# A change to a kernel

A Trainium2 kernel in Tile. Each change is traced through the code before it is run; then its result is given, and at the end why.

## The inputs

From the reference program:

~~~python
D_MODEL = 1024
BATCH = 1
SEQ = 1024
DEPTH = 1
RET_HEADS = 4
RET_QK_DIM = 128
RET_V_DIM = 256
RET_CHUNK = 128
RET_QK_W = RET_HEADS * RET_QK_DIM
RET_V_W = RET_HEADS * RET_V_DIM
NA_HEADS = 8
NA_HEAD_DIM = 64
NA_W = NA_HEADS * NA_HEAD_DIM
GRID_W = 64
NA_WIN_ROWS = 8
NA_WIN_COLS = 16
NA_Q_BLOCK_COLS = 16
NA_K_BLOCK_COLS = 32
NA_REL_ROWS = 2 * NA_WIN_ROWS - 1
NA_REL_COLS = 2 * NA_WIN_COLS - 1
D_FF = 2816
RMS_EPS = 1e-6
ROPE_BASE = 10000.0
NEG_INF = -1e30
MIX_SPLITS = (RET_QK_W, RET_QK_W, RET_V_W, RET_V_W, NA_W, NA_W, NA_W, D_MODEL, D_MODEL)
MIX_IN_W = sum(MIX_SPLITS)
kernel_name = "hybrid_retention_natten_macaron_block"
_drawn_inputs = setup_inputs
def setup_inputs(seed: int = 0) -> dict:
    key = jax.random.key(seed)
    ks = jax.random.split(key, 20)
    f32 = jnp.float32
    def w(k, shape, fan_in):
        return jax.random.normal(k, (DEPTH,) + shape, f32) * (fan_in ** -0.5)
    def gain(k):
        return 1.0 + 0.05 * jax.random.normal(k, (DEPTH, D_MODEL), f32)
    gamma0 = 1.0 - 2.0 ** (-5.0 - np.arange(RET_HEADS, dtype=np.float32))
    logit0 = jnp.asarray(np.log(gamma0 / (1.0 - gamma0)), f32)
    return {
        "x": jax.random.normal(ks[0], (BATCH, SEQ, D_MODEL), f32),
        "ffn1_pre_norm": gain(ks[1]),
        "ffn1_w_in": w(ks[2], (D_MODEL, 2 * D_FF), D_MODEL),
        "ffn1_w_out": w(ks[3], (D_FF, D_MODEL), D_FF),
        "ffn1_post_norm": gain(ks[4]),
        "mix_pre_norm": gain(ks[5]),
        "w_mix_in": w(ks[6], (D_MODEL, MIX_IN_W), D_MODEL),
        "ret_decay_fwd": logit0[None] + 0.1 * jax.random.normal(ks[7], (DEPTH, RET_HEADS), f32),
        "ret_decay_bwd": logit0[None] + 0.1 * jax.random.normal(ks[8], (DEPTH, RET_HEADS), f32),
        "na_rel_bias": 0.02 * jax.random.normal(ks[9], (DEPTH, NA_HEADS, NA_REL_ROWS, NA_REL_COLS), f32),
        "w_ret_out": w(ks[10], (RET_V_W, D_MODEL), RET_V_W),
        "w_na_out": w(ks[11], (NA_W, D_MODEL), NA_W),
        "w_mix_out": w(ks[12], (D_MODEL, D_MODEL), D_MODEL),
        "mix_post_norm": gain(ks[13]),
        "ffn2_pre_norm": gain(ks[14]),
        "ffn2_w_in": w(ks[15], (D_MODEL, 2 * D_FF), D_MODEL),
        "ffn2_w_out": w(ks[16], (D_FF, D_MODEL), D_FF),
        "ffn2_post_norm": gain(ks[17]),
    }
def setup_inputs(seed=0):
    import zlib
    import numpy as np
    out = dict(_drawn_inputs(seed))
    spreads = {}
    factors = {'na_rel_bias': 8.0, 'ffn2_post_norm': 3.635}
    for name, (base, spread) in spreads.items():
        noise = np.random.default_rng([zlib.crc32(name.encode()), seed]).standard_normal(out[name].shape)
        drawn = base * np.exp(spread * noise) if base else spread * noise
        out[name] = __import__('jax').numpy.asarray(drawn.astype(out[name].dtype))
    for name, factor in factors.items():
        out[name] = (out[name] * factor).astype(out[name].dtype)
    return out
~~~

## The kernel

This version passes the check below.

~~~python
from contextlib import ExitStack
import numpy as np
import concourse.bass as bass
import concourse.tile as tile
from concourse import mybir
from concourse.masks import make_identity
from concourse._compat import with_exitstack
F32 = mybir.dt.float32
F32R = mybir.dt.float32r
AF = mybir.ActivationFunctionType
ALU = mybir.AluOpType
AX = mybir.AxisListType
PSUM = bass.MemoryType.PSUM
DRAM = bass.MemoryType.DRAM
P = 128
D = 1024
S = 1024
KT = D // P
TT = S // P
DFF = 2816
FT = DFF // P
EPS = 1e-6
RH = 4
NHP = 4
KEY_OFF = (0, 8, 24, 32)
RET_SCALE = 128 ** -0.5
class Core:
    def __init__(self, tc, const, wpool, psum, dram):
        self.tc, self.nc = tc, tc.nc
        self.const, self.wpool, self.psum, self.dram = const, wpool, psum, dram
        nc = self.nc
        self.ident = const.tile([P, P], F32, name="ident")
        make_identity(nc, self.ident)
        self.mhalf = const.tile([P, 8], F32, name="mhalf")
        nc.gpsimd.memset(self.mhalf, -0.5)
        self.small = None
    def split(self, h, l, src, scale=None):
        nc = self.nc
        hf = h.bitcast(F32)
        if scale is None:
            nc.scalar.copy(h, src)
            nc.vector.tensor_tensor(l, src, hf, ALU.subtract)
        else:
            nc.scalar.activation(h, src, AF.Copy, scale=scale)
            nc.vector.scalar_tensor_tensor(l, src, scale, hf, op0=ALU.mult, op1=ALU.subtract)
    def store(self, dst, src):
        self.nc.gpsimd.dma_start(dst, src)
    def raw(self, src, n=D):
        raw = self.wpool.tile([P, D], F32, tag="wraw", name="wraw", bufs=3)
        self.nc.sync.dma_start(raw[:, :n], src)
        return raw
    def piece(self, src):
        h = self.wpool.tile([P, 512], F32R, tag="wh", name="wh", bufs=8)
        l = self.wpool.tile([P, 512], F32R, tag="wl", name="wl", bufs=8)
        self.split(h, l, src)
        return h, l
    def load_w(self, src):
        raw = self.raw(src)
        return [self.piece(raw[:, b * 512:(b + 1) * 512]) for b in range(2)]
    def mm3(self, ps, a, b, start, stop):
        mm = self.nc.tensor.matmul
        mm(ps, a[0], b[0], start=start, stop=False)
        mm(ps, a[0], b[1], start=False, stop=False)
        mm(ps, a[1], b[0], start=False, stop=stop)
    def bank(self, tag="ps", bufs=6):
        return self.psum.tile([P, 512], F32, tag=tag, name=tag, bufs=bufs)
    def rstd(self, ms, n):
        r = self.small.tile([P, 8], F32, tag="rstd", name="rstd", bufs=4)
        self.nc.gpsimd.tensor_tensor(r[:, :n], ms, self.mhalf[:, :n], ALU.pow)
        return r
    def norm_T(self, x, gain, t, pool, put):
        nc = self.nc
        xn = pool.tile([P, D], F32, tag="tmp", name="tmp", bufs=3)
        ss = self.small.tile([P, 2], F32, tag="ss", name="ss", bufs=4)
        nc.scalar.activation(xn, x, AF.Square, scale=1.0 / 32.0, accum_out=ss[:, 0:1])
        nc.vector.tensor_scalar(ss[:, 1:2], ss[:, 0:1], EPS, None, ALU.add)
        r = self.rstd(ss[:, 1:2], 1)
        nc.vector.scalar_tensor_tensor(xn, x, r[:, 0:1], gain, op0=ALU.mult, op1=ALU.mult)
        for g in range(2):
            pt = self.bank("pt", 2)
            for j in range(4):
                k = 4 * g + j
                nc.tensor.transpose(pt[:, j * P:(j + 1) * P], xn[:, k * P:(k + 1) * P], self.ident)
            put(t, g, pt.rearrange("p (k t) -> p k t", k=4))
    def proj_T(self, w, xop, nk, bank, h):
        for k in range(nk):
            ks = slice((k % 4) * P, (k % 4 + 1) * P)
            self.mm3(bank, [p[:, ks] for p in w[k // 4]], xop(k, h), k == 0, k == nk - 1)
    def out_proj(self, nk, lhs, wload, done, tail=2):
        for toks in ((0, 1, 2), (3, 4, 5), (6, 7)):
            banks = {t: [self.bank() for _ in range(2)] for t in toks}
            def one(t, k, a, w):
                for b in range(2):
                    self.mm3(banks[t][b], a[t], w[b], k == 0, k == nk - 1)
            for k in range(nk - tail):
                w, a = wload(k), lhs(k, toks)
                for t in toks:
                    one(t, k, a, w)
            last = [(k, lhs(k, toks), wload(k)) for k in range(nk - tail, nk)]
            for t in toks:
                for k, a, w in last:
                    one(t, k, a, w)
                done(t, banks[t])
class Filler:
    def __init__(self, gen):
        self.gen, self.marks = gen, set()
    def step(self):
        m = next(self.gen, "end")
        if m == "end":
            return False
        if m is not None:
            self.marks.add(m)
        return True
    def __call__(self, n):
        for _ in range(n):
            if not self.step():
                return
    def until(self, mark):
        while mark not in self.marks:
            assert self.step()
    def drain(self):
        while self.step():
            pass
class Ep:
    def __init__(self, c, pool, post, pre, half, resid, dst, put):
        self.c, self.pool, self.half, self.resid, self.dst, self.put = c, pool, half, resid, dst, put
        nc = c.nc
        self.post = pool.tile([P, D], F32, tag="gpost", name="gpost", bufs=1)
        nc.sync.dma_start(self.post, post)
        self.pre = None
        if pre is not None:
            self.pre = pool.tile([P, D], F32, tag="gpre", name="gpre", bufs=1)
            nc.sync.dma_start(self.pre, pre)
    def __call__(self, t, banks):
        c, nc = self.c, self.c.nc
        y = self.pool.tile([P, D], F32, tag="tmp", name="tmp", bufs=3)
        x = self.pool.tile([P, D], F32, tag="epx", name="epx", bufs=2)
        nc.sync.dma_start(x, self.resid(t))
        ss = c.small.tile([P, 3], F32, tag="ss3", name="ss3", bufs=4)
        f = 4.0 if self.half else 1.0
        for b in range(2):
            nc.scalar.activation(y[:, b * 512:(b + 1) * 512], banks[b], AF.Square,
                                 scale=(1.0 / 16.0 if self.half else 1.0 / 32.0), accum_out=ss[:, b:b + 1])
        nc.vector.tensor_scalar(ss[:, 2:3], ss[:, 0:1], ss[:, 1:2], f * EPS, ALU.add, ALU.add)
        r = c.rstd(ss[:, 2:3], 1)
        for b in range(2):
            bs = slice(b * 512, (b + 1) * 512)
            nc.vector.scalar_tensor_tensor(y[:, bs], banks[b], r[:, 0:1], self.post[:, bs],
                                           op0=ALU.mult, op1=ALU.mult)
        (nc.gpsimd if t < 6 else nc.vector).tensor_tensor(x, y, x, ALU.add)
        c.store(self.dst(t), x)
        if self.pre is not None:
            c.norm_T(x, self.pre, t, self.pool, self.put)
def plain_put(c, xop):
    def put(t, g, pt):
        ts = slice(t * P, (t + 1) * P)
        c.split(xop[0][g][:, :, ts], xop[1][g][:, :, ts], pt)
    return put
class Winograd:
    NAMES = ("a11", "a12", "a22", "s1", "s2", "s3", "s4")
    def __init__(self, c, pool, tmp):
        self.c, self.tmp = c, tmp
        self.op = {n: [pool.tile([P, 4, 512], F32R, name=f"{n}{q}") for q in "hl"] for n in self.NAMES}
    def part(self, n, ts):
        return [q[:, :, ts] for q in self.op[n]]
    def put(self, t, g, pt):
        c, nc = self.c, self.c.nc
        ts = slice((t % 4) * P, (t % 4 + 1) * P)
        if t < 4:
            c.split(*self.part(("a11", "a12")[g], ts), pt)
            return
        def tmp():
            return self.tmp.tile([P, 4, P], F32, tag="cmb", name="cmb", bufs=4)
        h1, l1 = [q.bitcast(F32) for q in self.part("a11", ts)]
        h2, l2 = [q.bitcast(F32) for q in self.part("a12", ts)]
        if g == 0:
            self.a21, self.s3 = tmp(), tmp()
            nc.scalar.copy(self.a21, pt)
            eng = nc.gpsimd if t < 6 else nc.vector
            eng.tensor_tensor(self.s3, h1, self.a21, ALU.subtract)
            eng.tensor_tensor(self.s3, self.s3, l1, ALU.add)
            return
        a21, s3 = self.a21, self.s3
        c.split(*self.part("a22", ts), pt)
        nc.vector.tensor_tensor(a21, pt, a21, ALU.add)
        c.split(*self.part("s3", ts), s3)
        nc.vector.tensor_tensor(s3, pt, s3, ALU.subtract)
        c.split(*self.part("s1", ts), a21)
        c.split(*self.part("s2", ts), s3)
        eng = nc.gpsimd if t < 7 else nc.vector
        eng.tensor_tensor(s3, h2, s3, ALU.subtract)
        eng.tensor_tensor(s3, s3, l2, ALU.add)
        c.split(*self.part("s4", ts), s3)
def xslice(xop):
    def f(k, h):
        s = slice(h * 512, (h + 1) * 512)
        return xop[0][k // 4][:, k % 4, s], xop[1][k // 4][:, k % 4, s]
    return f
class FfnIn:
    LEAD = 3
    def __init__(self, c, w_in, x, gd):
        self.c, self.w_in, self.x, self.gd = c, w_in, x, gd
        self.begun = []
    def product(self, a, b):
        bank = self.c.bank()
        ah, al = self.x.op[a]
        b = self.c.piece(b)
        for k in range(4):
            self.c.mm3(bank, [p[:, k * P:(k + 1) * P] for p in b], (ah[:, k], al[:, k]), k == 0, k == 3)
        return bank
    def lead(self):
        gs = [self.c.raw(self.w_in[i]) for i in range(self.LEAD)]
        self.begun = [(self.product("a11", g[:, :512]), self.product("a12", g[:, 512:])) for g in gs]
    def run(self, pool):
        c, nc = self.c, self.c.nc
        tt = nc.vector.tensor_tensor
        def tmp(tag, bufs):
            return pool.tile([P, 512], F32, tag=tag, name=tag, bufs=bufs)
        for i in range(FT):
            g, u = c.raw(self.w_in[i]), c.raw(self.w_in[FT + i])
            b11, b21, b12, b22 = g[:, :512], g[:, 512:], u[:, :512], u[:, 512:]
            t1, t2, t3, t4 = (tmp(f"t{n}", 1) for n in range(1, 5))
            c1, u2, u3 = tmp("c1", 2), tmp("u2", 2), tmp("u3", 2)
            gt = pool.tile([P, S], F32, tag="gt", name="gt", bufs=2)
            g0, g1 = gt[:, :512], gt[:, 512:]
            p1 = self.begun[i][0] if i < self.LEAD else self.product("a11", b11)
            nc.scalar.copy(c1, p1)
            tt(t1, b12, b11, ALU.subtract)
            tt(t2, b22, t1, ALU.subtract)
            p6 = self.product("s2", t2)
            tt(u2, p6, c1, ALU.add)
            p2 = self.begun[i][1] if i < self.LEAD else self.product("a12", b21)
            tt(c1, p2, c1, ALU.add)
            nc.scalar.activation(c1, c1, AF.Silu)
            tt(t3, b22, b12, ALU.subtract)
            p7 = self.product("s3", t3)
            tt(u3, p7, u2, ALU.add)
            p5 = self.product("s1", t1)
            tt(g1, p5, u3, ALU.add)
            tt(u2, p5, u2, ALU.add)
            tt(t4, b21, t2, ALU.subtract)
            p4 = self.product("a22", t4)
            tt(u3, p4, u3, ALU.add)
            nc.scalar.activation(u3, u3, AF.Silu)
            p3 = self.product("s4", b22)
            tt(g0, p3, u2, ALU.add)
            tt(g0, c1, g0, ALU.mult)
            tt(g1, u3, g1, ALU.mult)
            c.store(self.gd[i], gt)
def stream(c, pool, src):
    def lhs(k, toks):
        n = len(toks) * P
        raw = pool.tile([P, 384], F32, tag="graw", name="graw", bufs=2)
        h = pool.tile([P, 384], F32R, tag="gh", name="gh", bufs=3)
        l = pool.tile([P, 384], F32R, tag="gl", name="gl", bufs=3)
        c.nc.sync.dma_start(raw[:, :n], src(k)[:, toks[0] * P:toks[0] * P + n])
        c.split(h[:, :n], l[:, :n], raw[:, :n])
        return {t: (h[:, j * P:(j + 1) * P], l[:, j * P:(j + 1) * P]) for j, t in enumerate(toks)}
    return lhs
def na_core(c, pool, hp, d, bias, fill):
    nc = c.nc
    raw = [pool.tile([P, S], F32, tag=f"{n}raw", name=f"{n}raw", bufs=1) for n in "qk"]
    op = []
    for j, n in enumerate("qk"):
        nc.sync.dma_start(raw[j], d[f"n{n}"][hp])
        h = pool.tile([P, S], F32R, tag=f"{n}h", name=f"{n}h", bufs=1)
        l = pool.tile([P, S], F32R, tag=f"{n}l", name=f"{n}l", bufs=1)
        c.split(h, l, raw[j])
        op.append((h, l))
    (qh, ql), (kh, kl) = op
    ot = pool.tile([P, 16, 64], F32, tag="ot", name="ot", bufs=1)
    vop = {}
    def vload(cb):
        vr = pool.tile([P, 4, P], F32, tag="vraw", name="vraw", bufs=2)
        vh = pool.tile([P, 4, P], F32R, tag="vh", name="vh", bufs=2)
        vl = pool.tile([P, 4, P], F32R, tag="vl", name="vl", bufs=2)
        nc.sync.dma_start(vr, d["nvg"][cb][:, :, hp * P:(hp + 1) * P].rearrange("t p d -> p t d"))
        c.split(vh, vl, vr)
        vop[cb] = vh, vl
    def scores(rg, cb, bt):
        s = pool.tile([P, 2, 384], F32, tag="s", name="s", bufs=2)
        p = pool.tile([P, 2, 384], F32, tag="p", name="p", bufs=2)
        st = c.small.tile([P, 6], F32, tag="nast", name="nast", bufs=4)
        r0, off = 4 * rg, KEY_OFF[cb]
        qs = slice((rg * 4 + cb) * P, (rg * 4 + cb + 1) * P)
        for e in range(2):
            es = slice(64 * e, 64 * e + 64)
            bk = c.bank()[:, :384]
            bv = bk.rearrange("p (r c) -> p r c", c=32)
            def kv(t):
                return t[es].rearrange("p (r c) -> p r c", c=64)[:, r0:r0 + 12, off:off + 32]
            c.mm3(bv, (qh[es, qs], ql[es, qs]), (kv(kh), kv(kl)), True, True)
            nc.vector.tensor_tensor_reduce(s[:, e], bk, bt[:, e], scale=1.0, scalar=-3.0e38,
                                           op0=ALU.add, op1=ALU.max, accum_out=st[:, e:e + 1])
        nc.vector.tensor_scalar(st[:, 2:4], st[:, 0:2], -1.0, None, ALU.mult)
        for e in range(2):
            nc.scalar.activation(p[:, e], s[:, e], AF.Exp, bias=st[:, 2 + e:3 + e], accum_out=st[:, 4 + e:5 + e])
        rc = c.small.tile([P, 2], F32, tag="narc", name="narc", bufs=4)
        nc.vector.reciprocal(rc, st[:, 4:6])
        for e in range(2):
            nc.vector.tensor_scalar(p[:, e], p[:, e], rc[:, e:e + 1], None, ALU.mult)
        return p
    def flip(p):
        pth = pool.tile([P, 6, P], F32R, tag="pth", name="pth", bufs=2)
        ptl = pool.tile([P, 6, P], F32R, tag="ptl", name="ptl", bufs=2)
        for g in range(2):
            pt = c.bank("pt", 2)
            for j in range(3):
                i = 3 * g + j
                nc.tensor.transpose(pt[:, j * P:(j + 1) * P], p[:, i % 2, (i // 2) * P:(i // 2 + 1) * P], c.ident)
            c.split(pth[:, 3 * g:3 * g + 3], ptl[:, 3 * g:3 * g + 3],
                    pt[:, :384].rearrange("p (k t) -> p k t", k=3))
        return pth, ptl
    def values(rg, cb, pt):
        pth, ptl = pt
        po = c.bank()
        vh, vl = vop[cb]
        for k in range(3):
            c.mm3(po[:, :256].rearrange("p (e t) -> p e t", e=2), (vh[:, rg + k], vl[:, rg + k]),
                  (pth[:, 2 * k:2 * k + 2], ptl[:, 2 * k:2 * k + 2]), k == 0, k == 2)
        for e in range(2):
            es = slice(64 * e, 64 * e + 64)
            nc.scalar.copy(ot[es, 8 * rg:8 * rg + 8, 16 * cb:16 * cb + 16],
                           po[es, e * P:(e + 1) * P].rearrange("p (r c) -> p r c", c=16))
    fill(14)
    prev = None
    for var, units in ((0, ((0, 0),)), (3, ((1, 0),)), (1, ((0, 1), (0, 2))), (4, ((1, 1), (1, 2))),
                       (2, ((0, 3),)), (5, ((1, 3),))):
        bt = pool.tile([P, 2, 384], F32, tag="bt", name="bt", bufs=2)
        nc.sync.dma_start(bt, bias[hp, var])
        for rg, cb in units:
            if cb not in vop:
                vload(cb)
            p = scores(rg, cb, bt)
            fill(3)
            if prev:
                pt = flip(prev[2])
                fill(3)
                values(prev[0], prev[1], pt)
                fill(2)
            prev = rg, cb, p
    fill(4)
    pt = flip(prev[2])
    fill(3)
    values(prev[0], prev[1], pt)
    c.store(d["no"][hp], ot.rearrange("p r c -> p (r c)"))
class Decays:
    def __init__(self, c, pool, logits, tabs):
        nc = c.nc
        t = pool.tile([P, 8, 6], F32, name="dect")
        x = pool.tile([P, 8], F32, name="decx")
        nc.sync.dma_start(x, logits)
        a, e, z, w, s, lg = (t[:, :, i] for i in range(6))
        nc.vector.tensor_scalar(a, x, -1.0, None, ALU.mult)
        nc.vector.tensor_tensor(a, a, x, ALU.min)
        nc.scalar.activation(e, a, AF.Exp)
        nc.vector.tensor_scalar(w, e, 2.0, None, ALU.add)
        nc.vector.reciprocal(w, w)
        nc.vector.tensor_tensor(z, e, w, ALU.mult)
        nc.vector.tensor_tensor(w, z, z, ALU.mult)
        nc.vector.memset(s, 1.0 / 17.0)
        for n in (15, 13, 11, 9, 7, 5, 3, 1):
            nc.vector.tensor_tensor(s, s, w, ALU.mult)
            nc.vector.tensor_scalar(s, s, 1.0 / n, None, ALU.add)
        nc.vector.tensor_tensor(s, s, z, ALU.mult)
        nc.vector.tensor_scalar(lg, x, 0.0, None, ALU.min)
        nc.vector.scalar_tensor_tensor(lg, s, -2.0, lg, op0=ALU.mult, op1=ALU.add)
        self.lg = lg
        tb = pool.tile([P, 4], F32, name="dectb")
        nc.sync.dma_start(tb, tabs[:, 256:260])
        df = pool.tile([P, 2, P], F32, name="decd")
        nc.sync.dma_start(df.rearrange("p a b -> p (a b)"), tabs[:, :256])
        self.qd = pool.tile([P, 2, RH], F32, name="decq")
        self.kd = pool.tile([P, 2, RH], F32, name="deck")
        self.gc = pool.tile([P, 2, RH], F32, name="decg")
        self.dm = pool.tile([P, RH, P], F32, name="decm")
        for b in range(2):
            ls = lg[:, 4 * b:4 * b + 4]
            nc.vector.tensor_scalar(self.qd[:, b], ls, tb[:, b:b + 1], None, ALU.mult)
            nc.vector.tensor_scalar(self.kd[:, b], ls, tb[:, 2 + b:3 + b], None, ALU.mult)
            nc.vector.tensor_scalar(self.gc[:, b], ls, 128.0, None, ALU.mult)
        for h in range(RH):
            nc.vector.tensor_scalar(self.dm[:, h], df[:, 0], lg[:, h:h + 1], None, ALU.mult)
            nc.vector.scalar_tensor_tensor(self.dm[:, h], df[:, 1], lg[:, 4 + h:5 + h], self.dm[:, h],
                                           op0=ALU.mult, op1=ALU.add)
        for q in (self.qd, self.kd, self.gc, self.dm):
            nc.scalar.activation(q, q, AF.Exp)
        for q in (self.kd, self.dm):
            nc.vector.tensor_scalar(q, q, RET_SCALE, None, ALU.mult)
def ret_core(c, pool, h, d, dec, fill):
    nc = c.nc
    NC = TT
    ops = {}
    raw = {}
    for n in "qk":
        raw[n] = pool.tile([P, S], F32, tag=f"{n}raw", name=f"{n}raw", bufs=1)
        nc.sync.dma_start(raw[n], d[f"r{n}"][h])
        hh = pool.tile([P, S], F32R, tag=f"{n}h", name=f"{n}h", bufs=1)
        ll = pool.tile([P, S], F32R, tag=f"{n}l", name=f"{n}l", bufs=1)
        c.split(hh, ll, raw[n])
        ops[n] = hh, ll
    def vchunk(cc):
        vr = pool.tile([P, 256], F32, tag="vraw", name="vraw", bufs=2)
        vh = pool.tile([P, 256], F32R, tag="vh", name="vh", bufs=2)
        vl = pool.tile([P, 256], F32R, tag="vl", name="vl", bufs=2)
        nc.sync.dma_start(vr, d["rv"][cc][:, h * 256:(h + 1) * 256])
        c.split(vh, vl, vr)
        return vh, vl
    def kdec(b):
        kh = pool.tile([P, NC, P], F32R, tag="kdh", name="kdh", bufs=1)
        kl = pool.tile([P, NC, P], F32R, tag="kdl", name="kdl", bufs=1)
        for g in range(2):
            pt = c.bank("pt", 2)
            for j in range(4):
                nc.tensor.transpose(pt[:, j * P:(j + 1) * P], raw["k"][:, (4 * g + j) * P:(4 * g + j + 1) * P], c.ident)
            c.split(kh[:, 4 * g:4 * g + 4], kl[:, 4 * g:4 * g + 4],
                    pt.rearrange("p (k t) -> p k t", k=4), scale=dec.kd[:, b, h:h + 1])
        return kh, kl
    def update(b, kd, cc, v, old):
        up = c.bank()[:, :256]
        c.mm3(up, (kd[0][:, cc], kd[1][:, cc]), v, True, True)
        new = pool.tile([P, 256], F32, tag=f"st{b}", name=f"st{b}", bufs=2)
        if old is None:
            nc.scalar.copy(new, up)
        else:
            nc.vector.scalar_tensor_tensor(new, old, dec.gc[:, b, h:h + 1], up, op0=ALU.mult, op1=ALU.add)
        return new
    sbh = pool.tile([P, NC - 1, 256], F32R, tag="sbh", name="sbh", bufs=1)
    sbl = pool.tile([P, NC - 1, 256], F32R, tag="sbl", name="sbl", bufs=1)
    fill(8)
    kb = kdec(1)
    fill(4)
    st = None
    for cc in range(NC - 1, 0, -1):
        st = update(1, kb, cc, vchunk(cc), st)
        c.split(sbh[:, cc - 1], sbl[:, cc - 1], st)
        fill(2)
    kf = kdec(0)
    fill(4)
    def scores(cc):
        cs = slice(cc * P, (cc + 1) * P)
        sc = c.bank()[:, :P]
        c.mm3(sc, (ops["k"][0][:, cs], ops["k"][1][:, cs]), (ops["q"][0][:, cs], ops["q"][1][:, cs]), True, True)
        a = pool.tile([P, P], F32, tag="a", name="a", bufs=2)
        ah = pool.tile([P, P], F32R, tag="ah", name="ah", bufs=2)
        al = pool.tile([P, P], F32R, tag="al", name="al", bufs=2)
        nc.vector.tensor_tensor(a, sc, dec.dm[:, h], ALU.mult)
        c.split(ah, al, a)
        return ah, al
    def values(cc, a, st, sf):
        cs = slice(cc * P, (cc + 1) * P)
        v = vchunk(cc)
        q = ops["q"][0][:, cs], ops["q"][1][:, cs]
        cross = c.bank()
        if cc > 0:
            c.mm3(cross[:, :256], q, sf, True, True)
        if cc < NC - 1:
            c.mm3(cross[:, 256:], q, (sbh[:, cc], sbl[:, cc]), True, True)
        inner = c.bank()[:, :256]
        c.mm3(inner, a, v, True, True)
        if cc < NC - 1:
            st = update(0, kf, cc, v, st)
            sf = (pool.tile([P, 256], F32R, tag="sfh", name="sfh", bufs=2),
                  pool.tile([P, 256], F32R, tag="sfl", name="sfl", bufs=2))
            c.split(sf[0], sf[1], st)
        y = pool.tile([P, 256], F32, tag="y", name="y", bufs=2)
        yn = pool.tile([P, 256], F32, tag="yn", name="yn", bufs=2)
        if cc == 0:
            nc.scalar.activation(y, cross[:, 256:], AF.Copy, scale=dec.qd[:, 1, h:h + 1])
        else:
            nc.scalar.activation(y, cross[:, :256], AF.Copy, scale=dec.qd[:, 0, h:h + 1])
            if cc < NC - 1:
                nc.vector.scalar_tensor_tensor(y, cross[:, 256:], dec.qd[:, 1, h:h + 1], y, op0=ALU.mult, op1=ALU.add)
        nc.vector.tensor_tensor(y, inner, y, ALU.add)
        ss = c.small.tile([P, 2], F32, tag="ss", name="ss", bufs=4)
        nc.scalar.activation(yn, y, AF.Square, scale=1.0 / 16.0, accum_out=ss[:, 0:1])
        nc.vector.tensor_scalar(ss[:, 1:2], ss[:, 0:1], EPS, None, ALU.add)
        r = c.rstd(ss[:, 1:2], 1)
        nc.vector.tensor_scalar(yn, y, r[:, 0:1], None, ALU.mult)
        return yn, st, sf
    def store(cc, yn):
        cs = slice(cc * P, (cc + 1) * P)
        rg = pool.tile([P, 2, P], F32, tag="rg", name="rg", bufs=2)
        nc.sync.dma_start(rg, d["rg"][2 * h:2 * h + 2, :, cs].rearrange("k p t -> p k t"))
        pt = c.bank("pt", 2)
        for j in range(2):
            nc.tensor.transpose(pt[:, j * P:(j + 1) * P], yn[:, j * P:(j + 1) * P], c.ident)
        yt = pool.tile([P, 2, P], F32, tag="yt", name="yt", bufs=2)
        nc.vector.tensor_tensor(yt, pt[:, :256].rearrange("p (k t) -> p k t", k=2), rg, ALU.mult)
        c.store(d["ry"][2 * h:2 * h + 2, :, cs].rearrange("k p t -> p k t"), yt)
    st, sf, yn = None, None, None
    a = scores(0)
    fill(3)
    for cc in range(NC):
        nxt = scores(cc + 1) if cc < NC - 1 else None
        fill(2)
        prev, (yn, st, sf) = yn, values(cc, a, st, sf)
        fill(3)
        if prev is not None:
            store(cc - 1, prev)
        fill(2)
        a = nxt
    fill(4)
    store(NC - 1, yn)
@with_exitstack
def trunk_layer(ctx: ExitStack, tc, x, g1a, w1i, w1o, g1b, gma, wmt, wnv, wrv, logits, dtab, rope, bias,
                wro, wno, wmo, gmb, g2a, w2i, w2o, g2b, out):
    nc = tc.nc
    const = ctx.enter_context(tc.tile_pool(name="const", bufs=1))
    wpool = ctx.enter_context(tc.tile_pool(name="w", bufs=1))
    psum = ctx.enter_context(tc.tile_pool(name="psum", bufs=1, space=PSUM))
    dram = ctx.enter_context(tc.tile_pool(name="dram", bufs=1, space=DRAM))
    c = Core(tc, const, wpool, psum, dram)
    c.small = const
    def dt(name, shape):
        return dram.tile(shape, F32, name=name)
    gd = [[dt(f"g{n}_{i}", [P, S]) for i in range(FT)] for n in range(2)]
    x1, x2 = dt("x1", [S, D]), dt("x2", [S, D])
    d = {
        "nq": dt("nq", [NHP, P, S]), "nk": dt("nk", [NHP, P, S]), "nv": dt("nv", [16, 64, 512]), "nvg": dt("nvg", [4, 4, P, 512]),
        "no": dt("no", [NHP, P, S]), "rq": dt("rq", [RH, P, S]), "rk": dt("rk", [RH, P, S]),
        "rv": dt("rv", [TT, P, D]), "rg": dt("rg", [8, P, S]), "ry": dt("ry", [8, P, S]),
        "sr": dt("sr", [8, P, S]), "sn": dt("sn", [8, P, S]), "z": dt("z", [8, P, S]), "m": dt("m", [8, P, S]),
    }
    def rows(a):
        return lambda t: a[t * P:(t + 1) * P, :]
    def xtiles(pool, tag):
        return [[pool.tile([P, 4, S], F32R, tag=tag, name=tag, bufs=4) for _ in range(2)] for _ in range(2)]
    right, left = ExitStack(), ExitStack()
    def pool(stack, name, side="left"):
        return stack.enter_context(tc.tile_pool(name=name, bufs=1, side=side))
    gs = pool(left, "gs1")
    apool = pool(right, "a1", "right")
    with tc.tile_pool(name="norm1", bufs=1) as ep:
        wx = Winograd(c, apool, ep)
        g = ep.tile([P, D], F32, tag="gpre", name="gpre", bufs=1)
        nc.sync.dma_start(g, g1a)
        for t in range(TT):
            xt = ep.tile([P, D], F32, tag="epx", name="epx", bufs=2)
            nc.sync.dma_start(xt, x[t * P:(t + 1) * P, :])
            c.norm_T(xt, g, t, ep, wx.put)
        fin = FfnIn(c, w1i, wx, gd[0])
        fin.lead()
    with tc.tile_pool(name="fin1", bufs=1) as fp:
        fin.run(fp)
    right.close()
    xpool = pool(right, "xm", "right")
    xm = xtiles(xpool, "xm")
    with tc.tile_pool(name="ep1", bufs=1) as ep:
        c.out_proj(FT, stream(c, gs, lambda k: gd[0][k]), lambda k: c.load_w(w1o[k]),
                   Ep(c, ep, g1b, gma, True, rows(x), rows(x1), plain_put(c, xm)))
    left.close()
    xs = xslice(xm)
    y_stack = ExitStack()
    with tc.tile_pool(name="mix", bufs=1, side="right") as mix:
        def ev():
            return mix.tile([P, S], F32, tag="ev", name="ev", bufs=3)
        def proj(i, evict, dst):
            w = c.load_w(wmt[i])
            e = ev()
            for h in range(2):
                b = c.bank()
                for k in range(KT):
                    ks = slice((k % 4) * P, (k % 4 + 1) * P)
                    c.mm3(b, [p[:, ks] for p in w[k // 4]], xs(k, h), k == 0, k == KT - 1)
                    yield
                evict(e, b, h)
            c.store(dst, e)
        def vproj(src, groups, done):
            for toks in groups:
                banks = {t: c.bank() for t in toks}
                for k in range(KT):
                    if k % 2 == 0:
                        w = c.load_w(src[k // 2])
                    for t in toks:
                        tt = slice(t * P, (t + 1) * P)
                        c.mm3(banks[t], (xm[0][k // 4][:, k % 4, tt], xm[1][k // 4][:, k % 4, tt]),
                              w[k % 2], k == 0, k == KT - 1)
                        yield
                for t in toks:
                    done(t, banks[t])
        def act(func):
            def f(e, b, h):
                nc.scalar.activation(e[:, h * 512:(h + 1) * 512], b, func)
            return f
        def evict_nq(e, b, h):
            o = e[:, h * 512:(h + 1) * 512].rearrange("p (cb r c) -> p cb r c", cb=4, c=16)
            i = b.rearrange("p (r cb c) -> p cb r c", cb=4, c=16)
            for cb in range(4):
                nc.scalar.activation(o[:, cb], i[:, cb], AF.Copy, scale=0.125)
        def done_nv(t, b):
            e = ev()
            nc.scalar.copy(e[:, :512], b)
            c.store(d["nv"][2 * t:2 * t + 2].rearrange("r c d -> (r c) d"), e[:, :512])
        def done_rv(j):
            def f(t, b):
                e = ev()
                nc.scalar.copy(e[:, :512], b)
                c.store(d["rv"][t][:, j * 512:(j + 1) * 512], e[:, :512])
            return f
        cs = mix.tile([P, 2, S], F32, name="rope")
        nc.sync.dma_start(cs, rope)
        def rotary(e, b, h):
            hs = slice(h * 512, (h + 1) * 512)
            t = mix.tile([P, 512], F32, tag="rot", name="rot", bufs=2)
            nc.vector.tensor_tensor(e[:, hs], b, cs[:, 0, hs], ALU.mult)
            nc.vector.tensor_tensor(t[0:64], b[64:128], cs[64:128, 1, hs], ALU.mult)
            nc.vector.tensor_tensor(t[64:128], b[0:64], cs[0:64, 1, hs], ALU.mult)
            nc.vector.tensor_tensor(e[:, hs], e[:, hs], t, ALU.add)
        def products():
            yield from vproj(wnv, ((0, 1, 2), (3, 4, 5), (6, 7)), done_nv)
            for cb in range(4):
                nc.sync.dma_start(d["nvg"][cb].rearrange("t (r c) d -> (t r) c d", r=4),
                                  d["nv"][:, KEY_OFF[cb]:KEY_OFF[cb] + 32, :])
            for hp in range(NHP):
                yield from proj(16 + hp, evict_nq, d["nq"][hp])
                yield from proj(20 + hp, act(AF.Copy), d["nk"][hp])
                yield f"na{hp}"
            for j in range(2):
                yield from vproj(wrv[j], ((0, 1, 2), (3, 4, 5), (6, 7)), done_rv(j))
            for h in range(RH):
                yield from proj(h, rotary, d["rq"][h])
                yield from proj(4 + h, rotary, d["rk"][h])
                for j in range(2):
                    yield from proj(8 + 2 * h + j, act(AF.Silu), d["rg"][2 * h + j])
                yield f"ret{h}"
            for i in range(8):
                yield from proj(24 + i, act(AF.Sigmoid), d["sr"][i])
                yield from proj(32 + i, act(AF.Sigmoid), d["sn"][i])
        dec = Decays(c, mix, logits, dtab)
        fill = Filler(products())
        with tc.tile_pool(name="na", bufs=1) as na:
            for hp in range(NHP):
                fill.until(f"na{hp}")
                na_core(c, na, hp, d, bias, fill)
        with tc.tile_pool(name="ret", bufs=1) as ret:
            fill(12)
            for h in range(RH):
                fill.until(f"ret{h}")
                ret_core(c, ret, h, d, dec, fill)
        ypool = pool(y_stack, "y")
        def load_op(src, h, l):
            for k in range(4):
                raw = c.raw(src[k])
                c.split(h[:, k], l[:, k], raw)
                fill(10)
        yop = xtiles(ypool, "xy")
        for g in range(2):
            load_op(d["ry"][4 * g:4 * g + 4], yop[0][g], yop[1][g])
        fill.drain()
    right.close()
    gs = pool(right, "gs2", "right")
    ys = xslice(yop)
    with tc.tile_pool(name="o", bufs=1, side="right") as opool, tc.tile_pool(name="ro", bufs=1) as ro:
        oop = tuple((opool.tile([P, 4, S], F32R, name=f"o{q}"),) for q in "hl")
        os_ = xslice(oop)
        for i in range(8):
            w = c.load_w(wro[i])
            if i == 2:
                load_op(d["no"], oop[0][0], oop[1][0])
            z = ro.tile([P, S], F32, tag="z", name="z", bufs=4)
            nc.sync.dma_start(z, d["sr"][i])
            for h in range(2):
                hs = slice(h * 512, (h + 1) * 512)
                b = c.bank()
                c.proj_T(w, ys, KT, b, h)
                nc.vector.tensor_tensor(z[:, hs], b, z[:, hs], ALU.mult)
            c.store(d["z"][i], z)
        for i in range(8):
            if i % 2 == 0:
                w = c.load_w(wno[i // 2])
            m = ro.tile([P, S], F32, tag="m", name="m", bufs=4)
            nc.sync.dma_start(m, d["sn"][i])
            z = ro.tile([P, S], F32, tag="z", name="z", bufs=4)
            nc.sync.dma_start(z, d["z"][i])
            for h in range(2):
                hs = slice(h * 512, (h + 1) * 512)
                b = c.bank()
                c.proj_T(w[i % 2:], os_, 4, b, h)
                nc.vector.tensor_tensor(m[:, hs], b, m[:, hs], ALU.mult)
                nc.vector.tensor_tensor(m[:, hs], m[:, hs], z[:, hs], ALU.add)
            c.store(d["m"][i], m)
    y_stack.close()
    a_stack = ExitStack()
    apool = pool(a_stack, "a2", "right")
    with tc.tile_pool(name="ep2", bufs=1) as ep:
        wx = Winograd(c, apool, ep)
        c.out_proj(KT, stream(c, gs, lambda k: d["m"][k]), lambda k: c.load_w(wmo[k]),
                   Ep(c, ep, gmb, g2a, False, rows(x1), rows(x2), wx.put))
        fin = FfnIn(c, w2i, wx, gd[1])
        fin.lead()
    with tc.tile_pool(name="fin2", bufs=1) as fp:
        fin.run(fp)
    a_stack.close()
    with tc.tile_pool(name="ep3", bufs=1) as ep:
        c.out_proj(FT, stream(c, gs, lambda k: gd[1][k]), lambda k: c.load_w(w2o[k]),
                   Ep(c, ep, g2b, None, True, rows(x2), rows(out), None))
    left.close()
    right.close()
def _consts():
    f = np.float32
    i = np.arange(P)
    dtab = np.zeros((P, 260), f)
    dtab[:, :P] = np.maximum(i[None, :] - i[:, None], 0)
    dtab[:, P:256] = np.maximum(i[:, None] - i[None, :], 0)
    dtab[:, 256], dtab[:, 257], dtab[:, 258], dtab[:, 259] = i + 1, P - i, P - 1 - i, i
    inv = (f(1.0) / (f(10000.0) ** np.linspace(0.0, 1.0, 64, dtype=f))).astype(f)
    ang = (np.arange(S, dtype=f)[:, None] * inv[None, :]).astype(f).T
    cos, sin = np.cos(ang).astype(f), np.sin(ang).astype(f)
    rope = np.stack([np.concatenate([cos, cos]), np.concatenate([sin, -sin])], axis=1)
    return dtab, np.ascontiguousarray(rope)
def _bias_tiles(rel):
    out = np.empty((4, 6, P, 2, 384), np.float32)
    q = np.arange(P)
    k = np.arange(384)
    for rg in range(2):
        for v, cb in enumerate((0, 1, 3)):
            qr, qc = (8 * rg + q // 16)[:, None], (16 * cb + q % 16)[:, None]
            kr, kc = (4 * rg + k // 32)[None], (KEY_OFF[cb] + k % 32)[None]
            rs, ws = np.clip(qr - 4, 0, 8), np.clip(qc - 8, 0, 48)
            ok = (kr >= rs) & (kr < rs + 8) & (kc >= ws) & (kc < ws + 16)
            ri, ci = np.clip(kr - qr + 7, 0, 14), np.clip(kc - qc + 15, 0, 30)
            t = np.where(ok[None], rel[:, ri, ci], np.float32(-1e30))
            out[:, rg * 3 + v] = t.reshape(4, 2, P, 384).transpose(0, 2, 1, 3)
    return out
def _tiles_T(w, k):
    return np.ascontiguousarray(w.reshape(k, P, -1, P).transpose(2, 1, 0, 3).reshape(-1, P, k * P))
def kernel(**inputs):
    import concourse.bacc as _bacc
    from concourse.bass_utils import run_bass_kernel_spmd as _run
    a = {n: np.asarray(v)[0] for n, v in inputs.items()}
    def gain(n):
        return np.ascontiguousarray(np.broadcast_to(a[n][None], (P, D)))
    wm = a["w_mix_in"]
    wt = np.concatenate([wm[:, 0:1024], wm[:, 2048:4096], wm[:, 4608:6656]], axis=1)
    dtab, rope = _consts()
    logits = np.concatenate([a["ret_decay_fwd"], a["ret_decay_bwd"]])
    wno = _tiles_T(a["w_na_out"], 4).reshape(4, 2, P, 512).transpose(0, 2, 1, 3).reshape(4, P, D)
    arrays = [
        a["x"], gain("ffn1_pre_norm"), _tiles_T(a["ffn1_w_in"], KT), a["ffn1_w_out"].reshape(FT, P, D),
        gain("ffn1_post_norm"), gain("mix_pre_norm"), _tiles_T(wt, KT),
        wm[:, 4096:4608].reshape(4, 2, P, 512).transpose(0, 2, 1, 3).reshape(4, P, D),
        wm[:, 1024:2048].reshape(4, 2, P, 2, 512).transpose(3, 0, 2, 1, 4).reshape(2, 4, P, D), np.broadcast_to(logits[None], (P, 8)), dtab, rope,
        _bias_tiles(a["na_rel_bias"]), _tiles_T(a["w_ret_out"], KT), wno, a["w_mix_out"].reshape(KT, P, D),
        gain("mix_post_norm"), gain("ffn2_pre_norm"), _tiles_T(a["ffn2_w_in"], KT),
        a["ffn2_w_out"].reshape(FT, P, D), gain("ffn2_post_norm"),
    ]
    nc = _bacc.Bacc("TRN2", target_bir_lowering=False, num_devices=1)
    feeds, args = {}, []
    for i, v in enumerate(arrays):
        v = np.ascontiguousarray(v)
        feeds[f"in_{i}_dram"] = v
        args.append(nc.dram_tensor(f"in_{i}_dram", v.shape, mybir.dt.from_np(v.dtype), kind="ExternalInput").ap())
    args.append(nc.dram_tensor("out_0_dram", (S, D), F32, kind="ExternalOutput").ap())
    with tile.TileContext(nc) as tc:
        trunk_layer(tc, *args)
    r = _run(nc, [feeds], core_ids=[0])
    return r.results[0]["out_0_dram"].reshape(1, S, D)
~~~

## The check

Each version is built for the chip and then run in the instruction-level simulator with its race detector on. The run must end, and the outputs must be finite and agree with the reference within bounds. A version can fail by a data race, a semaphore race, a deadlock, NaN or inf, wrong values, a read of memory that it has not written, or a refusal by the build. The simulator fills memory that was never written with NaN and refuses most reads of bytes that still belong to an earlier tile. Tile gives a tile its slot at its first write; tiles of one tag take their slots in the order in which the code first writes them, while other ready work may be reordered; a deadlock over slots is found when the kernel is built. The race detector takes semaphore waits and drains, with what follows from them, as order. Queue order serves between TensorE's matmuls and transposes, except in the row-tile case below; on another engine it does not order a compute instruction's write after an earlier compute instruction's read, whatever the distance. It also counts as data races, when nothing orders them, two engines on one PSUM bank and 32-partition quadrant, reads included; two matmuls from different row tiles of one tiling mode into one bank and quadrant; and two Pool instructions in which different Q7 cores both read or both write the same 16 partitions, the cores being counted from each operand's start partition. A wait on an engine's compute instruction covers its earlier compute instructions. Most reads of SBUF or PSUM bytes last written under another tensor's name are refused, padding included.

## Change 1, to the kernel above

~~~diff
--- before.py
+++ after.py
@@ -86,17 +86,27 @@
         for k in range(nk):
             ks = slice((k % 4) * P, (k % 4 + 1) * P)
             self.mm3(bank, [p[:, ks] for p in w[k // 4]], xop(k, h), k == 0, k == nk - 1)
-    def out_proj(self, nk, lhs, wload, done, tail=2):
-        for toks in ((0, 1, 2), (3, 4, 5), (6, 7)):
+    def out_proj(self, nk, lhs, wload, done, groups=((0, 1, 2), (3, 4, 5), (6, 7)), tail=2, keep=0):
+        kept = {}
+        for gi, toks in enumerate(groups):
             banks = {t: [self.bank() for _ in range(2)] for t in toks}
+            order = list(range(nk))
+            if kept:
+                order = order[nk - keep:] + order[:nk - keep]
             def one(t, k, a, w):
                 for b in range(2):
-                    self.mm3(banks[t][b], a[t], w[b], k == 0, k == nk - 1)
-            for k in range(nk - tail):
-                w, a = wload(k), lhs(k, toks)
+                    self.mm3(banks[t][b], a[t], w[b], k == order[0], k == order[-1])
+            def weights(k):
+                w = kept[k] if k in kept else wload(k)
+                if gi == len(groups) - 2 and k >= nk - keep:
+                    kept[k] = w
+                return w
+            tl = tail if len(toks) > 1 else 0
+            for k in order[:nk - tl]:
+                w, a = weights(k), lhs(k, toks)
                 for t in toks:
                     one(t, k, a, w)
-            last = [(k, lhs(k, toks), wload(k)) for k in range(nk - tail, nk)]
+            last = [(k, lhs(k, toks), weights(k)) for k in order[nk - tl:]]
             for t in toks:
                 for k, a, w in last:
                     one(t, k, a, w)
@@ -197,9 +207,8 @@
         return xop[0][k // 4][:, k % 4, s], xop[1][k // 4][:, k % 4, s]
     return f
 class FfnIn:
-    LEAD = 3
-    def __init__(self, c, w_in, x, gd):
-        self.c, self.w_in, self.x, self.gd = c, w_in, x, gd
+    def __init__(self, c, w_in, x, gd, held, saved):
+        self.c, self.w_in, self.x, self.gd, self.held, self.saved = c, w_in, x, gd, held, saved
         self.begun = []
     def product(self, a, b):
         bank = self.c.bank()
@@ -208,9 +217,16 @@
         for k in range(4):
             self.c.mm3(bank, [p[:, k * P:(k + 1) * P] for p in b], (ah[:, k], al[:, k]), k == 0, k == 3)
         return bank
-    def lead(self):
-        gs = [self.c.raw(self.w_in[i]) for i in range(self.LEAD)]
-        self.begun = [(self.product("a11", g[:, :512]), self.product("a12", g[:, 512:])) for g in gs]
+    def lead(self, pool):
+        for i in range(self.saved + self.held):
+            g = self.c.raw(self.w_in[i])
+            ps = [self.product("a11", g[:, :512]), self.product("a12", g[:, 512:])]
+            if i < self.saved:
+                sb = [pool.tile([P, 512], F32, name=f"lead{i}{n}") for n in range(2)]
+                for a, b in zip(sb, ps):
+                    self.c.nc.scalar.copy(a, b)
+                ps = sb
+            self.begun.append(ps)
     def run(self, pool):
         c, nc = self.c, self.c.nc
         tt = nc.vector.tensor_tensor
@@ -223,13 +239,13 @@
             c1, u2, u3 = tmp("c1", 2), tmp("u2", 2), tmp("u3", 2)
             gt = pool.tile([P, S], F32, tag="gt", name="gt", bufs=2)
             g0, g1 = gt[:, :512], gt[:, 512:]
-            p1 = self.begun[i][0] if i < self.LEAD else self.product("a11", b11)
+            p1 = self.begun[i][0] if i < len(self.begun) else self.product("a11", b11)
             nc.scalar.copy(c1, p1)
             tt(t1, b12, b11, ALU.subtract)
             tt(t2, b22, t1, ALU.subtract)
             p6 = self.product("s2", t2)
             tt(u2, p6, c1, ALU.add)
-            p2 = self.begun[i][1] if i < self.LEAD else self.product("a12", b21)
+            p2 = self.begun[i][1] if i < len(self.begun) else self.product("a12", b21)
             tt(c1, p2, c1, ALU.add)
             nc.scalar.activation(c1, c1, AF.Silu)
             tt(t3, b22, b12, ALU.subtract)
@@ -529,7 +545,7 @@
     right, left = ExitStack(), ExitStack()
     def pool(stack, name, side="left"):
         return stack.enter_context(tc.tile_pool(name=name, bufs=1, side=side))
-    gs = pool(left, "gs1")
+    early = pool(left, "early")
     apool = pool(right, "a1", "right")
     with tc.tile_pool(name="norm1", bufs=1) as ep:
         wx = Winograd(c, apool, ep)
@@ -539,8 +555,9 @@
             xt = ep.tile([P, D], F32, tag="epx", name="epx", bufs=2)
             nc.sync.dma_start(xt, x[t * P:(t + 1) * P, :])
             c.norm_T(xt, g, t, ep, wx.put)
-        fin = FfnIn(c, w1i, wx, gd[0])
-        fin.lead()
+        fin = FfnIn(c, w1i, wx, gd[0], 3, 2)
+        fin.lead(early)
+    gs = pool(left, "gs1")
     with tc.tile_pool(name="fin1", bufs=1) as fp:
         fin.run(fp)
     right.close()
@@ -686,9 +703,10 @@
     with tc.tile_pool(name="ep2", bufs=1) as ep:
         wx = Winograd(c, apool, ep)
         c.out_proj(KT, stream(c, gs, lambda k: d["m"][k]), lambda k: c.load_w(wmo[k]),
-                   Ep(c, ep, gmb, g2a, False, rows(x1), rows(x2), wx.put))
-        fin = FfnIn(c, w2i, wx, gd[1])
-        fin.lead()
+                   Ep(c, ep, gmb, g2a, False, rows(x1), rows(x2), wx.put),
+                   groups=((0, 4, 1), (5, 2, 6), (3,), (7,)), keep=4)
+        fin = FfnIn(c, w2i, wx, gd[1], 3, 0)
+        fin.lead(None)
     with tc.tile_pool(name="fin2", bufs=1) as fp:
         fin.run(fp)
     a_stack.close()
~~~

### Trace

1. Hunks in order.
 - `out_proj`: adds `groups`, `keep`, the dict `kept`, a per-group k order, start/stop by `order[0]`/`order[-1]`, and no tail for one-token groups. It touches `wh`/`wl` (8 slots each), `ps` banks and `lhs`.
 - `FfnIn.__init__`: `LEAD` gives way to `held` and `saved`.
 - `lead(pool)`: makes `saved + held` pairs; the first `saved` pairs are copied to SBUF tiles `lead{i}{n}`.
 - `run`: tests `i < len(self.begun)`.
 - `trunk_layer`, top: pool `early` on the left; `gs1` opens after `norm1`.
 - First FFN: `FfnIn(c, w1i, wx, gd[0], 3, 2)`.
 - Mix output: `groups=((0, 4, 1), (5, 2, 6), (3,), (7,)), keep=4`; second FFN with held 3, saved 0.

2. `out_proj` with default arguments (FT=22). `keep=0`, so `k >= nk - keep` never holds, `kept` stays empty and `order` is 0..21. With `tl` = 2, the loop covers 0..19 and the tail 20, 21. Start falls at k=0 and stop at k=21. This is the old behaviour.

3. `out_proj` with `keep=4`, nk=8. Groups 0 and 1: order 0..7, tail 6, 7. Group 2, `(3,)`: `gi == len(groups) - 2`, `tl` = 0, weights 0..7 are loaded and 4..7 are kept. Each `load_w` takes two `wh` and two `wl`, so the kept four fill all 8 slots of each tag. Does group 3 then starve? Its order is 4,5,6,7,0,1,2,3; k=4 uses the kept pieces with start true, and its matmuls are the last readers of two slots, so the load of k=0 can take them. `Ep` between the groups writes no `wh`. No cycle arises here.

4. Winograd order. `put` for t>=4 reads `a11` and `a12` of t-4 at `ts = t % 4`. The sequence is 0,4,1,5,2,6,3,7, so each t-4 is written before its t. Those reads are of written bytes.

5. `lhs` with the new groups. Does `stream` honour a non-consecutive group? It loads `src(k)[:, toks[0] * P:toks[0] * P + n]` and returns `{t: (h[:, j * P:(j + 1) * P], ...) for j, t in enumerate(toks)}`. For (0,4,1): columns 0..383, tokens 0,1,2; bank 4 receives token 1 and bank 1 receives token 2. For (5,2,6): columns 640..1023, tokens 5,6,7; bank 2 receives token 6 and bank 6 token 7. Nothing is out of bounds, but tokens 4, 1, 2 and 6 get another token's mix output. Groups (3,) and (7,) are right. No hunk alters `stream`, so this gives finite wrong values if the run gets there.

6. Space in the first FFN. During `fin1`: `a1` 14×8192 = 114688; `w` 12288+16384+16384 = 45056; `fin1` 8192+12288+8192 = 28672; `early` 4×2048 = 8192; `gs1` 3072+4608+4608 = 12288; const 512+32 plus five small tags at 4×32 each = 1184. The total is 210080 bytes, under about 208 KiB. The existing `ep2` phase sums to the same: 114688+45056+36864+12288+1184 = 210080. Left pools open and close in stack order: `early`, `norm1` closed, `gs1`, `fin1` closed.

7. `lead` copies. `self.c.nc.scalar.copy(a, b)` reads PSUM and writes SBUF fp32, which ScalarE may do. The `lead{i}{n}` names are distinct, so each has its own slot, and `early` stays open until `left.close()` after `ep1`. `run` reads them in iterations 0 and 1: legal operands, written first.

8. PSUM banks in `lead` with held 3, saved 2. `bank()` has tag `ps`, 6 bufs. i=0 takes two banks and is copied out; i=1 likewise. The condition `if i < self.saved` saves the *first* pairs, so the pairs left in PSUM are i=2, 3, 4: six banks, all of `ps`. The `pt` tag is separate and cannot lend one.

9. `run`, iteration 0. `p1 = self.begun[0][0]` is SBUF, so `nc.scalar.copy(c1, p1)` frees no bank. Next, `p6 = self.product("s2", t2)` asks for a seventh `ps` tile. Can one of the six be freed before it? The readers of `begun[2][0]` and `begun[2][1]` are iteration 2's `nc.scalar.copy(c1, p1)` and `tt(c1, p2, c1, ALU.add)`; pairs 3 and 4 are read later still.

10. Could iteration 2's copy be moved ahead? It is the first write of the third `c1`, and `tmp("c1", 2)` has two slots. c1(0) and c1(1) are written from SBUF. c1(0) is read by `tt(u2, p6, c1, ALU.add)` and finally by `tt(g0, c1, g0, ALU.mult)`, so its slot needs p6(0). c1(1) needs p6(1), whose bank is first written after p6(0)'s. So p6(0) waits for a bank, the bank waits for c1(2), c1(2) waits for c1(0)'s release, and that waits for p6(0): a closed cycle.

11. Check against the earlier scheme. There, pairs 0, 1, 2 were held, also six banks. In iteration 0 the copy of `begun[0][0]` freed a bank for p6(0), whose read then let p2(0) free another; two banks circulated. The cycle is therefore particular to saving the first pairs. Nor can the scheduler hold back lead pairs 3 and 4, since tiles of one tag are first written in code order and theirs precede p6(0).

12. Second FFN: saved 0, held 3 gives pairs 0..2 in six banks, and iteration 0 frees one at once. No fault there.

13. Ranking: the slot cycle in the first `fin.run` holds on every schedule and is found when the kernel is built. The mismatched tokens in `stream` would give wrong values only in a run that is never reached. The forecast is a deadlock over `ps` banks at build.

Verdict before the run: it deadlocks (chance of passing: 2 in 100).

### Result

The version deadlocked.

~~~text
DeadlockException: Deadlock detected!
Tile c1_833 (needed by I-837, InstTensorCopy from kernel.py::243) is waiting for a slot of tag 'c1' (without tag= or offset=, a tile's tag is its name) of pool 'fin1' (bufs=2); all of that tag's slots are held by c1_605, c1_719.
Tile ps_612 (needed by I-617, InstMatmult from kernel.py::62) is waiting for a slot of tag 'ps' (without tag= or offset=, a tile's tag is its name) of pool 'psum' (bufs=6); all of that tag's slots are held by ps_484, ps_501, ps_520, ps_537, ps_556, ps_573.
Tile wh_786 (needed by I-788, InstTensorCopy from kernel.py::41) is waiting for a slot of tag 'wh' (without tag= or offset=, a tile's tag is its name) of pool 'w' (bufs=8); all of that tag's slots are held by wh_613, wh_634, wh_652, wh_672, wh_691, wh_727, wh_748, wh_766.
Tile wraw_939 (needed by I-940, InstDMACopy from kernel.py::50) is waiting for a slot of tag 'wraw' (without tag= or offset=, a tile's tag is its name) of pool 'w' (bufs=3); all of that tag's slots are held by wraw_713, wraw_825, wraw_827.
Tile t4_832 (needed by I-898, InstTensorTensor from kernel.py::257) is waiting for a slot of tag 't4' (without tag= or offset=, a tile's tag is its name) of pool 'fin1' (bufs=1); all of that tag's slots are held by t4_718.
If the tiles on a line above must be live at the same time, raise bufs= for their tag or give some of them another tag.
  line 773, in kernel: with tile.TileContext(nc) as tc:
~~~

## Trying a fix

Steps 8 to 10 found this cycle: `ps_612` is p6(0), its six holders are pairs 2 to 4, and `c1_833` is c1(2) behind `c1_605` and `c1_719`. The saved pairs must be the later ones, computed first. Step 5's token mismatch in `stream` needs mending too.

~~~diff
--- before.py
+++ after.py
@@ -210,5 +210,5 @@
     def __init__(self, c, w_in, x, gd, held, saved):
         self.c, self.w_in, self.x, self.gd, self.held, self.saved = c, w_in, x, gd, held, saved
-        self.begun = []
+        self.begun = {}
     def product(self, a, b):
         bank = self.c.bank()
@@ -219,13 +219,13 @@
         return bank
     def lead(self, pool):
-        for i in range(self.saved + self.held):
+        for i in (*range(self.held, self.held + self.saved), *range(self.held)):
             g = self.c.raw(self.w_in[i])
             ps = [self.product("a11", g[:, :512]), self.product("a12", g[:, 512:])]
-            if i < self.saved:
+            if i >= self.held:
                 sb = [pool.tile([P, 512], F32, name=f"lead{i}{n}") for n in range(2)]
                 for a, b in zip(sb, ps):
                     self.c.nc.scalar.copy(a, b)
                 ps = sb
-            self.begun.append(ps)
+            self.begun[i] = ps
     def run(self, pool):
         c, nc = self.c, self.c.nc
@@ -270,5 +270,7 @@
         h = pool.tile([P, 384], F32R, tag="gh", name="gh", bufs=3)
         l = pool.tile([P, 384], F32R, tag="gl", name="gl", bufs=3)
-        c.nc.sync.dma_start(raw[:, :n], src(k)[:, toks[0] * P:toks[0] * P + n])
+        step = len(toks) if toks[-1] - toks[0] == len(toks) - 1 else 1
+        for j in range(0, len(toks), step):
+            c.nc.sync.dma_start(raw[:, j * P:(j + step) * P], src(k)[:, toks[j] * P:(toks[j] + step) * P])
         c.split(h[:, :n], l[:, :n], raw[:, :n])
         return {t: (h[:, j * P:(j + 1) * P], l[:, j * P:(j + 1) * P]) for j, t in enumerate(toks)}
~~~

Pairs 3 and 4 pass through PSUM first; pairs 0 to 2 then hold six banks, and iteration 0's copy frees one for `p6`. Groups (0, 4, 1) and (5, 2, 6) load each token's own columns by three DMAs into disjoint parts of `raw`. Space stays at 210080 bytes. The remaining risk is the kept weights, which fill all eight `wh` and `wl` slots until group 3 reads k=4; the order looks acyclic, so a pass is likely. Chance of passing: 90 in 100.

The patched version passed the check.

The patched version passes, so both faults are gone for the check and the kept weights cause no deadlock; it was not run on a chip. It cures the slot cycle and keeps all five lead pairs, the groups and `keep=4`. In exchange, (0, 4, 1) and (5, 2, 6) now take three loads per k instead of one. No run tested the `lead` or the `stream` edit alone. The printed code shows no other place to mend.

## Why change 1 failed

Two rules decide the case. A `ps` slot is free for a new tile only after the last reader of the tile in it, and a closed ring of such waits is found when the kernel is built; the check states the second and the message shows both. Before the change, iteration 0's copy of a held pair freed a bank before p6 needed one.

The second fault follows from the code: the keys that `stream` returns have to name the columns it loaded. The old groups were consecutive, so one slice from `toks[0]` was right.

On a chip. The build stops while the instructions are being ordered, so no program exists and nothing reaches a chip.

The trace in hindsight. The verdict and the predicted kind of failure were right. Steps 8 to 10 decided it, and they hold. Recounted: 210080 bytes in `fin1` and in `ep2`, 4 × 2 = 8 kept `wh` pieces, 14 × 8192 = 114688. Step 11's account of the earlier scheme agrees with that kernel having passed.

Step 5's fault never showed in a run of its own, since the build stopped first; the code settles it, and the patched version mends it. Step 3's kept weights ran in the patched version and raised no deadlock, as that step had argued. No step rested on left-out lines.

To carry over. When results computed ahead fill every slot of a tag, trace whether a reader that frees one of those slots can run before the next tile of that tag is needed; reading a result already copied elsewhere frees none of them. When a change reorders a group, check every helper that assumed its members were consecutive.
